# Two-layer transformer trunk with mixed attention, adaptive modulation and squared-ReLU MLP

A Trainium2 kernel in raw Bass, and a series of changes to it. Each change is traced through the code, then its result is given.

The kernel runs `DEPTH` = 2 layers over 512 tokens, with `X` kept in SBUF and the weights streamed through a ring of 8 slabs. Most matmul operands are split into a high and a low part, and `three` adds three products in PSUM. Attention is a software pipeline over 64 units, four query tiles for each of 16 heads: the tensor engine scores, transposes and forms the PV product, the vector engine takes maxima, reciprocals and low parts, the scalar engine does the exponentials and high parts, and Pool normalises `prob`. The tensor, vector and scalar engines run the same step index with their own lags, Pool runs over the units, and counting semaphores such as `scored`, `maxed`, `exped`, `normed`, `pt_ready`, `pv_done` and `y_ready` order the reuse of banks and slots. The sync engine loads slabs and the bias `band` under `slab_free`, `maxed` and `head_ready`.

## The inputs

The reference program's inputs, by name, type and shape:

~~~text
x: float32 [1, 512, 1024]
c: float32 [1, 1024]
w_ada: float32 [2, 1024, 6144]
b_ada: float32 [2, 6144]
w_in: float32 [2, 1024, 2208]
mla_q_norm: float32 [2, 384]
mla_w_uq: float32 [2, 384, 384]
mla_kv_norm: float32 [2, 256]
mla_w_ukv: float32 [2, 256, 512]
gqa_q_norm: float32 [2, 64]
gqa_k_norm: float32 [2, 64]
rel_bias: float32 [32, 4]
w_o: float32 [2, 1024, 1024]
ln1_g: float32 [2, 1024]
ln1_b: float32 [2, 1024]
w1: float32 [2, 1024, 4096]
w2: float32 [2, 4096, 1024]
ln2_g: float32 [2, 1024]
ln2_b: float32 [2, 1024]
~~~

## The kernel

This version passes the check below. Parts that the changes do not touch are left out, as marked.

~~~python
import concourse.bass as bass
from concourse import mybir
from contextlib import ExitStack
import numpy as np
D = 1024
S = 512
DEPTH = 2
P = 128
KT = D // P
TT = S // P
HD = 64
FF = 4 * D
GROUPS = FF // 512
RQ, RKV, NOPE, ROPE = 384, 256, 64, 32
ALPHA = (2 * DEPTH) ** 0.25
EPS = 1e-6
SC_A = HD ** -0.5
SC_B = (NOPE + ROPE) ** -0.5
RING = 8
CHUNKS = [("w_in", 1440, 384), ("w_in", 1824, 384), ("w_in", 768, 384), ("w_in", 1152, 288),
          ("w_in", 512, 256), ("w_in", 0, 512), ("w_o", 0, 512), ("w_o", 512, 512)]
C_QA, C_QKV, B_CQ, B_CKV, A_V, A_QK, WO0, WO1 = range(8)
WO_ORDER = [4, 5, 6, 7, 0, 1, 2, 3]
PRE = 8 * len(CHUNKS)
SLABS = PRE + 16 * GROUPS
NBLK = 12
AHEAD = 4
OWN = NBLK - AHEAD
ADA_LOADS = {7: [0], 8: [1], 13: [2], 17: [3], 24: [4], 26: [5], 38: [6], 42: [7], 47: [8], 49: [9], 52: [10],
             55: [11, 12, 13], 58: [14], 60: [15]}
JOBS = [("ln0", 4, 0), ("ln1", 4, 0), ("cqa", 4, 0), ("cqkv", 4, 0), ("bcq", 4, 0), ("bckv", 4, 0),
# ... lines 32 to 34 left out
JOB = {name: i for i, (name, _, _) in enumerate(JOBS)}
READY = {"ln0": 4, "ln1": 4, "tc": 4, "tk": 4, "tkv": 3, "uq": 4, "uk": 2, "bv": 4, "ln2": 4, "ln3": 4}
A_PRE = sum(a for _, a, _ in JOBS)
D_PRE = sum(d for _, _, d in JOBS)
A_LAYER = A_PRE + 4 * (GROUPS - 1) + AHEAD
D_LAYER = D_PRE + 8 * GROUPS
B_LAYER = sum(READY.values())
HEADS = [("C", h) for h in range(8)] + [("A", h) for h in range(4)] + [("B", h) for h in range(4)]
NH = len(HEADS)
KV = [i // 4 if i < 8 else i - 6 for i in range(NH)]
NKV = KV[-1] + 1
UNITS = NH * TT
T_LAG, LO_LAG, PV_LAG = 3, 4, 6
ATT_STEPS = UNITS + PV_LAG + 1
OUT_AT = [(4 + h // 2, h % 2) if m == "C" else (h // 2, h % 2) if m == "A" else (2 + h // 2, h % 2)
          for m, h in HEADS]
def a_before(name):
    return sum(a for _, a, _ in JOBS[:JOB[name]])
def d_before(name):
    return sum(d for _, _, d in JOBS[:JOB[name]])
def ready_before(name):
    return sum(READY.get(n, 0) for n, _, _ in JOBS[:JOB[name]])
def trunk(nc, t_in, out, scratch):
    F32, F32R = mybir.dt.float32, mybir.dt.float32r
    ALU, ACT, AX = mybir.AluOpType, mybir.ActivationFunctionType, mybir.AxisListType
    with ExitStack() as ctx:
        usable = nc.sbuf_usable_end - nc.sbuf_base - 1024
        arena = ctx.enter_context(nc.sbuf_tensor("arena", [P, usable // 4], F32))
# ... lines 63 to 66 left out
        def keep(name, shape, dt=F32):
            n = int(np.prod(shape[1:])) * 4
            n = -(-n // 32) * 32
            t = nc.alloc_sbuf_tensor_at(name, list(shape), dt, offset=cursor[0])
            cursor[0] += n
            return t
        X = keep("X", [P, TT, D])
# ... lines 74 to 94 left out
        stats = keep("stats", [P, TT, 12])
        mv = keep("mv", [P, TT, 8])
        msq = keep("msq", [P, TT, 16])
        rms = keep("rms", [P, TT, 16])
        mhalf = keep("mhalf", [P, 16])
        smax = keep("smax", [P, 4, 4])
        tmp = keep("tmp", [P, 2, S])
        u0 = cursor[0]
        def over(name, shape, at, dt=F32):
            n = int(np.prod(shape[1:])) * 4
            assert u0 + at + n <= nc.sbuf_usable_end, (name, u0 + at + n, nc.sbuf_usable_end)
            return nc.alloc_sbuf_tensor_at(name, list(shape), dt, offset=u0 + at)
        qkA = over("qkA", [P, 4, S], 0)
        qC = over("qC", [P, 4, S], 8192)
        kC = over("kC", [P, S], 16384)
        qB = over("qB", [P, 4, S], 18432)
        kB = over("kB", [P, 4, S], 26624)
        vA = over("vA", [P, TT, 256], 34816)
        vB = over("vB", [P, TT, 256], 38912)
        vC = over("vC", [P, TT, 128], 43008)
        q_hi = over("q_hi", [P, 2, S], 45056, F32R)
        q_lo = over("q_lo", [P, 2, S], 49152, F32R)
        k_hi = over("k_hi", [P, 2, S], 53248, F32R)
        k_lo = over("k_lo", [P, 2, S], 57344, F32R)
        v_hi = over("v_hi", [P, 2, TT, HD], 61440, F32R)
        v_lo = over("v_lo", [P, 2, TT, HD], 63488, F32R)
        pt_hi = over("pt_hi", [P, 2, TT, 256], 65536, F32R)
        pt_lo = over("pt_lo", [P, 2, TT, 256], 73728, F32R)
        prob = over("prob", [P, 4, S], 81920)
        band = over("band", [P, 896], 90112)
        ckv = over("ckv", [P, TT, 288], 0)
        cst = over("cst", [P, TT, 640], 18432)
        rt1 = over("rt1", [P, 512], 28672)
        rt2 = over("rt2", [P, 512], 30720)
        rsq = over("rsq", [P, TT, 640], 45056)
        sq_cq = over("sq_cq", [P, TT, RQ], 55296)
# ... lines 131 to 150 left out
        bank = [ctx.enter_context(nc.psum_tensor(f"bank{i}", [P, 512], F32)) for i in range(8)]
        def banks(job):
            return bank[4:] if job % 2 else bank[:4]
        def t_bank(u):
            return bank[(3, 4, 7)[u % 3]]
        def sem(name):
            return ctx.enter_context(nc.semaphore(name))
# ... lines 158 to 179 left out
        scored, maxed, exped, summed, normed, transposed, pt_hi_done, pt_ready, pv_done, y_hi_done, y_ready = map(
            sem, ("scored", "maxed", "exped", "summed", "normed", "transposed", "pt_hi_done", "pt_ready",
                  "pv_done", "y_hi_done", "y_ready"))
        relu_done, h2_ready, acc_zero = sem("relu_done"), sem("h2_ready"), sem("acc_zero")
        var_ready, rstd_ready, shift_ready = sem("var_ready"), sem("rstd_ready"), sem("shift_ready")
        dve_step, pool_step = sem("dve_step"), sem("pool_step")
        passed = sem("passed")
        f32 = lambda ap: ap.bitcast(F32)
        def wait_apart(engine, semaphore, value):
            engine.wait_ge(semaphore, value)
            engine.sem_inc(passed, 1)
        MV_MEAN, MV_VAR, MV_VE, MV_RSTD, MV_SHIFT = range(5)
        block = ctx.enter_context(nc.Block())
        @block.sync
        def _(sp):
            sp.dma_start(c_col[:, 0, :], t_in["c_col"]).then_inc(c_in, 16)
            sp.dma_start(rel[:, :], t_in["rel_bias"]).then_inc(rel_in, 16)
            def ada_load(lay, col, half):
                src = t_in["w_ada"][lay, 512 * half:512 * half + 512, col].rearrange("(k p) n -> p k n", p=P)
                sp.dma_start(ada_w[:, half, :, :], src).then_inc(ada_in[half], 16)
                if half == 0:
                    sp.dma_start(ada_b[0:1, :], t_in["b_ada"][lay, :, col]).then_inc(ada_in[0], 16)
            sp.wait_ge(setup_pool, 1)
            for n in range(2 * AHEAD):
# ... lines 204 to 211 left out
                if n == 2 * AHEAD - 1:
                    sp.dma_start(ropeT[:, :, :], t_in["ropeT"]).then_inc(const_in, 16)
                    sp.dma_start(ropeK[:, :, :, :], t_in["ropeK"]).then_inc(const_in, 16)
            def slab(dst_slot, src, at):
                wait_apart(sp, slab_free, at)
                sp.dma_start(slab_raw[:, dst_slot, 0:src.shape[-1]], src).then_inc(slab_in[dst_slot], 16)
            with sp.Fori(0, DEPTH) as l:
                for i in range(PRE):
# ... lines 220 to 237 left out
                    if i == 55:
                        for h in range(4):
                            if h == 0:
                                wait_apart(sp, bank_ready, l * B_LAYER + ready_before("wo0"))
                                wait_apart(sp, head_ready, l * NH + 1)
                            else:
                                wait_apart(sp, maxed, l * UNITS + 4 * (8 + h))
                            src = bass.AP(tensor=scratch.tensor, offset=scratch.offset + h * P * 1024 + 127,
                                          ap=[[1023, P], [1, 896]])
                            sp.dma_start(band[:, :], src).then_inc(band_in, 16)
                wait_apart(sp, y_ready, l * NH + NH)
                sp.dma_start(lnrow[:, 0, :], t_in["ln_rows"][l, 0:1, :].broadcast_to([P, D])).then_inc(ln_in, 16)
                sp.dma_start(lnrow[:, 1, :], t_in["ln_rows"][l, 1:2, :].broadcast_to([P, D])).then_inc(ln_in, 16)
                def w1_slabs(g, at, slot):
                    for k in range(8):
                        slab(slot + k, t_in["w1"][l, k * P:(k + 1) * P, bass.ds(g * 512, 512)], at + k)
                def w2_slabs(g, at, slot):
                    for j in range(2):
                        for f in range(4):
                            slab(slot + 4 * j + f, t_in["w2"][l, bass.ds(g * 512 + f * P, P), 512 * j:512 * j + 512],
                                 at + 4 * j + f)
                w1_slabs(0, l * SLABS + PRE + 1, 0)
                nxt = sp.snap(1 - l)
                def ahead(b, half):
                    wait_apart(sp, ada_half, l * 2 * NBLK + b * 2 + (2 * NBLK + half - 1))
                    ada_load(nxt, bass.ds(b * 512, 512), half)
                with sp.Fori(0, GROUPS // 2 - 1) as it:
# ... lines 265 to 286 left out
        def _(pool):
            steps = [0]
            def step(ins):
                ins.then_inc(pool_step, 1)
                steps[0] += 1
                return steps[0]
            pool.sem_inc(ln_in, 1)
            pool.memset(ada_b[:, :], 0.0).then_inc(setup_pool, 1)
            pool.memset(ones[:, :], 1.0).then_inc(setup_pool, 1)
            pool.memset(mhalf[:, :], -0.5).then_inc(setup_pool, 1)
            pool.wait_ge(setup_pool, 3)
            pool.affine_select(out=ident[:, :], in_=ones[:, :], compare_op=ALU.is_equal, fill=0.0, base=0,
                               pattern=[[-1, P]], channel_multiplier=1).then_inc(setup_pool, 1)
            pool.memset(lnrow[:, 0, :], 1.0).then_inc(setup_pool, 1)
            pool.memset(lnrow[:, 1, :], 0.0).then_inc(setup_pool, 1)
            pool.wait_ge(setup_pool, 6)
            PER = 2 * TT + TT + 2 * TT + 2 * TT + 2 + 4
            with pool.Fori(0, DEPTH) as l:
                steps[0] = 0
                def after(n):
                    pool.wait_ge(pool_step, l * PER + n)
                def affine(which, tokens_read, rows):
                    pool.wait_ge(bank_ready, tokens_read)
                    if which == 0:
                        pool.wait_ge(ln_in, l * 64 + 1)
                    else:
                        pool.wait_ge(ln_in, l * 64 + 33)
                    for t in range(TT):
                        n = step(pool.tensor_tensor(X[:, t, :], X[:, t, :], lnrow[:, 0, :], ALU.mult))
                        after(n)
                        pool.tensor_tensor(X[:, t, :], X[:, t, :], lnrow[:, 1, :], ALU.add).then_inc(x_ready, 1)
                def inv_sqrt(dst, src, n, out_sem):
                    after(step(pool.tensor_scalar(dst, src, EPS, 1.0, ALU.add, ALU.mult)))
                    pool.tensor_tensor(dst, dst, mhalf[:, 0:n], ALU.pow).then_inc(out_sem, 1)
                affine(0, l * B_LAYER + 8, 0)
                for t in range(TT):
                    wait_apart(pool, cms_done, l * TT + t + 1)
                    inv_sqrt(rms[:, t, 0:10], msq[:, t, 0:10], 10, crstd_done)
                for n in range(2 * TT):
                    wait_apart(pool, bms_done, l * 8 + n + 1)
                    j = 10 + n // TT
                    inv_sqrt(rms[:, n % TT, j:j + 1], msq[:, n % TT, j:j + 1], 1, brstd_done)
                for u in range(UNITS):
                    wait_apart(pool, summed, l * UNITS + u + 1)
                    p = prob[:, u % 4, :]
                    pool.tensor_scalar(p, p, smax[:, u % 4, 2:3], 1.0, ALU.mult, ALU.mult).then_inc(normed, 1)
                for t in range(TT):
                    wait_apart(pool, var_ready, l * 8 + t + 1)
                    inv_sqrt(mv[:, t, MV_RSTD:MV_RSTD + 1], mv[:, t, MV_VAR:MV_VAR + 1], 1, rstd_ready)
                affine(1, l * B_LAYER + B_LAYER, 1)
                pool.memset(acc[:, :, :], 0.0).then_inc(acc_zero, 1)
                for t in range(2, TT):
                    wait_apart(pool, x_ready, l * 8 + 4 + t + 1)
                    step(pool.tensor_scalar(X[:, t, :], X[:, t, :], ALPHA, 1.0, ALU.mult, ALU.mult))
                pool.wait_ge(evac_dve, l * D_LAYER + D_LAYER - 8)
                for j in range(2):
# ... lines 343 to 358 left out
            pool.tensor_tensor(X[:, 0, :], X[:, 0, :], lnrow[:, 0, :], ALU.mult).then_inc(pool_step, 1)
            pool.wait_ge(pool_step, DEPTH * PER + 1)
            pool.tensor_tensor(X[:, 0, :], X[:, 0, :], lnrow[:, 1, :], ALU.add).then_inc(x_ready, 1)
        @block.scalar
        def _(act):
            act.wait_ge(c_in, 16)
            act.activation(c_col[:, 1, :], c_col[:, 0, :], ACT.Exp, scale=-1.0).then_inc(setup_act, 1)
            for b in range(AHEAD):
                act.wait_ge(mod_ready, b + 1)
                act.activation(mod_a[:, 4 * b:4 * b + 4], bank[b][:, 0:4], ACT.Copy,
                               bias=float(b >= 2)).then_inc(setup_act, 1)
            act.wait_ge(setup_dve, 2 + 4)
            act.dma_start(scratch.rearrange("h p n -> p h n"), frow[:, :, :]).then_inc(band_out, 16)
            act.wait_ge(x_in, 16)
            act.sem_inc(xhat_ready, 8)
            with act.Fori(0, DEPTH) as l:
                def split(i, lay, slot, width):
                    act.wait_ge(slab_in[slot], (l * (SLABS // RING) + i // RING + 1) * 16 if isinstance(i, int)
                                else i)
                    act.activation(slab_hi[:, slot, 0:width], slab_raw[:, slot, 0:width], ACT.Copy
                                   ).then_inc(slab_hi_done, 1)
                def evac(dst, src, **kw):
                    act.activation(dst, src, ACT.Copy, **kw).then_inc(evac_act, 1)
# ... lines 382 to 392 left out
                def slab_job_done(chunk):
                    act.wait_ge(slab_free, l * SLABS + RING + 8 * (chunk + 1))
                def ada_evac(job, n):
                    for b in range(2):
                        act.wait_ge(mod_ready, l * NBLK + AHEAD + n + b + 1)
                        src = banks(JOB[job])[b]
                        if n in (0, 6):
                            evac(gate[:, n // 6, 512 * b:512 * b + 512], src[:, :], bias=1.0)
                        else:
                            c = 4 * (n - 2 + b)
                            evac(mod_m[:, c:c + 4], src[:, 0:4], bias=float(n == 4))
# ... lines 404 to 511 left out
                def v_src(i):
                    m, h = HEADS[i]
                    if m == "C":
                        return vC[:, :, 64 * (h // 4):64 * (h // 4) + 64]
                    return (vA if m == "A" else vB)[:, :, 64 * h:64 * h + 64]
                def prepare_head(i):
                    m, h = HEADS[i]
                    new = i == 0 or KV[i] != KV[i - 1]
                    s, ks = i % 2, KV[i] % 2
                    if i >= 2:
                        act.wait_ge(scored, l * UNITS + 4 * (i - 1))
                    if m == "B":
                        act.activation(k_hi[0:96, ks, :], kB[0:96, h, :], ACT.Copy)
                        act.activation(q_hi[0:96, s, :], qB[0:96, h, :], ACT.Copy).then_inc(head_hi, 1)
                        return
                    if m == "C":
                        qs, ksrc, kp = qC[:, h // 2, :], kC[:, :], 64 * (h // 4)
                    else:
                        qs, ksrc, kp = qkA[:, h // 2, :], qkA[:, 2 + h // 2, :], 64 * (h % 2)
                    qp = 64 * (h % 2)
                    if new:
                        for to in (kp, 64 - kp):
                            act.activation(k_hi[to:to + 64, ks, :], ksrc[kp:kp + 64, :], ACT.Copy)
                    act.activation(q_hi[qp:qp + 64, s, :], qs[qp:qp + 64, :], ACT.Copy).then_inc(head_hi, 1)
                act.wait_ge(evac_act, l * A_LAYER + a_before("wo0"))
                act.wait_ge(evac_dve, l * D_LAYER + d_before("wo0"))
                act.wait_ge(bank_ready, l * B_LAYER + ready_before("wo0"))
                prepare_head(0)
                for s in range(ATT_STEPS):
                    if s < UNITS:
                        m, _ = HEADS[s // TT]
                        act.wait_ge(maxed, l * UNITS + s + 1)
                        if s >= 4:
                            act.wait_ge(transposed, l * UNITS + s - 3)
                        src = prob[:, s % 4, :] if m == "A" else bank[s % 3][:, :]
                        act.activation(prob[:, s % 4, :], src, ACT.Exp, bias=smax[:, s % 4, 0:1],
                                       accum_out=smax[:, s % 4, 1:2]).then_inc(exped, 1)
                    u = s - T_LAG
                    if 0 <= u < UNITS:
                        act.wait_ge(transposed, l * UNITS + u + 1)
                        half = u // 2
                        if half >= 2 and u % 2 == 0:
                            act.wait_ge(pv_done, l * (UNITS // 2) + half - 1)
                        act.activation(pt_hi[:, half % 2, :, (u % 2) * P:(u % 2) * P + P],
                                       t_bank(u)[:, :].rearrange("p (k q) -> p k q", k=TT), ACT.Copy
                                       ).then_inc(pt_hi_done, 1)
                    i = s // TT
                    if s % TT == 1 and 2 <= i:
                        j = i - 2
                        act.wait_ge(pv_done, l * (UNITS // 2) + 2 * (j + 1))
                        kt, hf = OUT_AT[j]
                        act.activation(hT_hi[64 * hf:64 * hf + 64, kt, :], bank[5 + j % 2][0:64, :], ACT.Copy
                                       ).then_inc(y_hi_done, 1)
                    if s % TT == 0 and i + 1 < NH:
                        prepare_head(i + 1)
                    if s % TT == 2 and i < NH and (i == 0 or KV[i] != KV[i - 1]):
                        if i >= 2:
                            act.wait_ge(pv_done, l * (UNITS // 2) + 2 * (i - 1))
                        act.activation(v_hi[:, KV[i] % 2, :, :], v_src(i), ACT.Copy).then_inc(v_hi_done, 1)
                def normalise(n, t):
                    act.wait_ge(shift_ready, l * 8 + 4 * n + t + 1)
                    for j in range(2):
                        xs = X[:, t, 512 * j:512 * j + 512]
                        act.activation(xs, xs, ACT.Identity, scale=mv[:, t, MV_RSTD:MV_RSTD + 1],
                                       bias=mv[:, t, MV_SHIFT:MV_SHIFT + 1]).then_inc(xhat_ready, 1)
                for i in range(56, 64):
                    split(i, l, i % RING, 512)
# ... lines 579 to 591 left out
                ROUND = (PRE + 8) // RING
# ... lines 593 to 620 left out
                def mod_evac(b, src):
                    act.wait_ge(mod_ready, l * NBLK + b + (NBLK + 1))
                    act.activation(mod_a[:, bass.ds(b * 4, 4)], src[:, 0:4], ACT.Copy).then_inc(evac_act, 1)
# ... lines 624 to 633 left out
        def _(dve):
# ... lines 635 to 643 left out
            SETUP_STEPS = 2 + AHEAD * 6
            def ada_piece(k, slot):
                dst = ada_sum[:, slot, :]
                return dve.scalar_tensor_tensor(
                    out=dst, in0=ada_w[:, k // 4, k % 4, :], scalar=c_col[:, 1, k:k + 1],
                    in1=ada_b[:, :] if k == 0 else dst, op0=ALU.mult, op1=ALU.add)
# ... lines 650 to 669 left out
            PER = DVE_STEPS
            with dve.Fori(0, DEPTH) as l:
                steps[0] = 0
                def now():
                    return l * PER + (SETUP_STEPS + steps[0])
                def step(ins):
                    ins.then_inc(dve_step, 1)
                    steps[0] += 1
                def settle():
                    dve.wait_ge(dve_step, now())
                def split(i, width, slot=None, at=None):
                    slot = i % RING
                    dve.wait_ge(slab_hi_done, l * SLABS + i + 1)
                    dve.tensor_tensor(slab_lo[:, slot, 0:width], slab_raw[:, slot, 0:width],
                                      f32(slab_hi[:, slot, 0:width]), ALU.subtract).then_inc(slab_lo_done, 1)
                def split_tmp(job, which):
                    for b in range(4):
                        k = b + (4 if job in ("ln1", "ln3") else 0)
                        dve.wait_ge(evac_act, l * A_LAYER + a_before(job) + b + 1)
                        step(dve.tensor_copy(hT_hi[:, k, :], tmp[:, k % 2, :]))
                        settle()
                        dve.tensor_tensor(hT_lo[:, k, :], tmp[:, k % 2, :], f32(hT_hi[:, k, :]), ALU.subtract
                                          ).then_inc(ht_ready, 1)
# ... lines 693 to 733 left out
                def scale_c(t, n, col, r):
                    r1 = rt1[:, 0:64 * n].rearrange("p (n d) -> p n d", n=n)
                    xs = cst[:, t, col:col + 64 * n].rearrange("p (n d) -> p n d", n=n)
                    return dve.tensor_tensor(xs, r1, rms[:, t, r:r + n].unsqueeze(2).broadcast_to([P, n, HD]), ALU.mult)
# ... lines 738 to 776 left out
                for b in range(3):
                    dve.wait_ge(bT_hi_done, l * 5 + b + 1)
                    dve.scalar_tensor_tensor(out=cqT_lo[:, b, :], in0=banks(JOB["tk"])[1 + b][:, :],
                                             scalar=colpack[:, 32 + b:33 + b], in1=f32(cqT_hi[:, b, :]),
                                             op0=ALU.mult, op1=ALU.subtract).then_inc(evac_dve, 1)
                for k in range(6):
                    split(40 + k, 512)
                    ada(3, k)
                for b in range(2):
                    dve.wait_ge(bT_hi_done, l * 5 + 3 + b + 1)
                    dve.scalar_tensor_tensor(out=ckvT_lo[:, b, :], in0=banks(JOB["tkv"])[b][:, :],
                                             scalar=colpack[:, 35 + b:36 + b], in1=f32(ckvT_hi[:, b, :]),
                                             op0=ALU.mult, op1=ALU.subtract).then_inc(evac_dve, 1)
                for k in range(6, 8):
                    split(40 + k, 512)
# ... lines 792 to 805 left out
                for h in range(4):
                    ins = dve.tensor_tensor(qB[64:96, h, :], tmp[32 * h:32 * h + 32, 0, :],
                                            tmp[32 * h:32 * h + 32, 1, :], ALU.add)
                step(ins)
                def v_src(i):
                    m, h = HEADS[i]
                    if m == "C":
                        return vC[:, :, 64 * (h // 4):64 * (h // 4) + 64]
                    return (vA if m == "A" else vB)[:, :, 64 * h:64 * h + 64]
                def prepare_head(i):
                    m, h = HEADS[i]
                    new = i == 0 or KV[i] != KV[i - 1]
                    s, ks = i % 2, KV[i] % 2
                    dve.wait_ge(head_hi, l * NH + i + 1)
                    if m == "B":
                        dve.tensor_tensor(k_lo[0:96, ks, :], kB[0:96, h, :], f32(k_hi[0:96, ks, :]), ALU.subtract)
                        dve.tensor_tensor(q_lo[0:96, s, :], qB[0:96, h, :], f32(q_hi[0:96, s, :]), ALU.subtract
                                          ).then_inc(head_ready, 1)
                        return
                    if m == "C":
                        qs, ksrc, kp = qC[:, h // 2, :], kC[:, :], 64 * (h // 4)
                    else:
                        qs, ksrc, kp = qkA[:, h // 2, :], qkA[:, 2 + h // 2, :], 64 * (h % 2)
                    qp = 64 * (h % 2)
                    if new:
                        for to in (kp, 64 - kp):
                            dve.tensor_tensor(k_lo[to:to + 64, ks, :], ksrc[kp:kp + 64, :],
                                              f32(k_hi[kp:kp + 64, ks, :]), ALU.subtract)
                    dve.tensor_tensor(q_hi[64 - qp:128 - qp, s, :], qs[qp:qp + 64, :],
                                      f32(q_hi[qp:qp + 64, s, :]), ALU.subtract).then_inc(head_ready, 1)
                prepare_head(0)
                for s in range(ATT_STEPS):
                    if s < UNITS:
                        m, h = HEADS[s // TT]
                        dve.wait_ge(scored, l * UNITS + s + 1)
                        if s >= 4:
                            dve.wait_ge(exped, l * UNITS + s - 3)
                        if m == "A":
                            qt = s % TT
                            if qt == 0:
                                dve.wait_ge(band_in, (l * 4 + h + 1) * 16)
                            wait_apart(dve, transposed, l * UNITS + s - 3)
                            step(dve.tensor_tensor_reduce(prob[:, s % 4, :], bank[s % 3][:, :],
                                                          band[:, 384 - P * qt:896 - P * qt], 1.0, -3.0e38,
                                                          ALU.add, ALU.max, smax[:, s % 4, 3:4]))
                            settle()
                            dve.tensor_scalar(smax[:, s % 4, 0:1], smax[:, s % 4, 3:4], -1.0, None, ALU.mult
                                              ).then_inc(maxed, 1)
                        else:
                            dve.tensor_reduce(smax[:, s % 4, 0:1], bank[s % 3][:, :], AX.X, ALU.max, negate=True
                                              ).then_inc(maxed, 1)
                    u = s - 1
                    if 0 <= u < UNITS:
                        dve.wait_ge(exped, l * UNITS + u + 1)
                        if u >= 4:
                            dve.wait_ge(normed, l * UNITS + u - 3)
                        dve.reciprocal(smax[:, u % 4, 2:3], smax[:, u % 4, 1:2]).then_inc(summed, 1)
                    u = s - LO_LAG
                    if 0 <= u < UNITS:
                        half = u // 2
                        dve.wait_ge(pt_hi_done, l * UNITS + u + 1)
                        cols = slice((u % 2) * P, (u % 2) * P + P)
                        dve.tensor_tensor(pt_lo[:, half % 2, :, cols],
                                          t_bank(u)[:, :].rearrange("p (k q) -> p k q", k=TT),
                                          f32(pt_hi[:, half % 2, :, cols]), ALU.subtract).then_inc(pt_ready, 1)
                    i = s // TT
                    if s % TT == 2 and 2 <= i:
                        j = i - 2
                        dve.wait_ge(y_hi_done, l * NH + j + 1)
                        kt, hf = OUT_AT[j]
                        dve.tensor_tensor(hT_lo[64 * hf:64 * hf + 64, kt, :], bank[5 + j % 2][0:64, :],
                                          f32(hT_hi[64 * hf:64 * hf + 64, kt, :]), ALU.subtract).then_inc(y_ready, 1)
                    if s % TT == 1 and i + 1 < NH:
                        prepare_head(i + 1)
                    if s % TT == 3 and i < NH and (i == 0 or KV[i] != KV[i - 1]):
                        dve.wait_ge(v_hi_done, l * NKV + KV[i] + 1)
                        dve.tensor_tensor(v_lo[:, KV[i] % 2, :, :], v_src(i), f32(v_hi[:, KV[i] % 2, :, :]),
                                          ALU.subtract).then_inc(v_ready, 1)
                def evac_at(n, j, t):
                    return l * D_LAYER + ((d_before("wo0") if n == 0 else D_LAYER - 8) + 4 * j + t)
                def residual(set_, n, j, t):
                    xs = X[:, t, 512 * j:512 * j + 512]
                    dve.tensor_tensor(tmp[:, t % 2, :], set_[t][:, :], gate[:, n, 512 * j:512 * j + 512],
                                      ALU.mult).then_inc(evac_dve, 1)
                    dve.wait_ge(evac_dve, evac_at(n, j, t) + 1)
                    step(dve.scalar_tensor_tensor(out=xs, in0=xs, scalar=ALPHA if n == 0 else 1.0,
                                                  in1=tmp[:, t % 2, :], op0=ALU.mult, op1=ALU.add))
                    settle()
                    step(dve.bn_stats(stats[:, t, 6 * j:6 * j + 6], xs))
                def moments(t):
                    wait_apart(dve, dve_step, now())
                    dve.bn_aggr(mv[:, t, 0:2], stats[:, t, :].rearrange("p (c s) -> p c s", c=2)).then_inc(var_ready, 1)
                def tile_ready(n, t, done_at):
                    if t < TT - 1:
                        dve.wait_ge(tile_done, l * 6 + 3 * n + t + 1)
                    else:
                        dve.wait_ge(slab_free, done_at)
                def shift(n, t):
                    dve.wait_ge(rstd_ready, l * 8 + 4 * n + t + 1)
                    dve.tensor_scalar(mv[:, t, MV_SHIFT:MV_SHIFT + 1], mv[:, t, 0:1], mv[:, t, MV_RSTD:MV_RSTD + 1],
                                      -1.0, ALU.mult, ALU.mult).then_inc(shift_ready, 1)
# ... lines 907 to 930 left out
                for i in range(70, 72):
                    split(i, 512)
                def split_at(slot, at):
                    dve.wait_ge(slab_hi_done, at)
                    dve.tensor_tensor(slab_lo[:, slot, :], slab_raw[:, slot, :], f32(slab_hi[:, slot, :]),
                                      ALU.subtract).then_inc(slab_lo_done, 1)
                def square_relu(u, f, at):
                    dve.wait_ge(evac_act, at)
                    step_g(dve.tensor_tensor(sqr[:, f % 2, :], relu[:, f % 2, :], relu[:, f % 2, :], ALU.mult))
                    step_g(dve.tensor_copy(h2_hi[:, u, f, :], sqr[:, f % 2, :]))
                    dve.tensor_tensor(h2_lo[:, u, f, :], sqr[:, f % 2, :], f32(h2_hi[:, u, f, :]), ALU.subtract
                                      ).then_inc(h2_ready, 1)
                group_steps = [0, 0]
                def step_g(ins):
                    ins.then_inc(dve_step, 1)
                    group_steps[0] += 1
                    dve.wait_ge(dve_step, l * PER + group_steps[1] + (SETUP_STEPS + steps[0] + group_steps[0]))
                for k in range(4):
                    split_at(k, l * SLABS + (PRE + 8 + k + 1))
# ... lines 950 to 955 left out
                def add_up(set_, j, gm, done):
                    dve.wait_ge(slab_free, done)
                    for t in range(TT):
                        dst = acc[:, t, 512 * j:512 * j + 512]
                        dve.tensor_tensor(dst, set_[t][:, :], dst, ALU.add).then_inc(evac_dve, 1)
# ... lines 961 to 971 left out
                GS = 3 + 8
# ... lines 973 to 1037 left out
            for t in range(1, TT):
                dve.wait_ge(xhat_ready, DEPTH * 16 + 2 * t + 2)
                dve.tensor_tensor(X[:, t, :], X[:, t, :], lnrow[:, 0, :], ALU.mult).then_inc(dve_step, 1)
                dve.wait_ge(dve_step, DEPTH * PER + SETUP_STEPS + t)
                dve.tensor_tensor(X[:, t, :], X[:, t, :], lnrow[:, 1, :], ALU.add).then_inc(out_ready, 1)
        @block.tensor
        def _(pe):
            pe.sem_inc(slab_free, RING)
            pe.wait_ge(setup_pool, 4)
            def mod_cols(dst, src):
                for c in range(4):
                    ins = pe.matmul(dst[:, c:c + 1], src[:, P * c:P * c + P], ones[:, 0:1], start=True, stop=True)
                ins.then_inc(mod_ready, 1)
# ... lines 1051 to 1060 left out
            with pe.Fori(0, DEPTH) as l:
                def free_after(job):
                    j = JOB[job]
                    a = a_before(job) - (JOBS[j - 1][1] if j >= 1 else 0)
                    d = d_before(job) - (JOBS[j - 1][2] if j >= 1 else 0)
                    if a:
                        pe.wait_ge(evac_act, l * A_LAYER + a)
                    if d:
                        pe.wait_ge(evac_dve, l * D_LAYER + d)
                def three(dst, a_hi, a_lo, w_hi, w_lo, first, last):
                    pe.matmul(dst, a_hi, w_hi, start=first, stop=False)
                    pe.matmul(dst, a_hi, w_lo, start=False, stop=False)
                    return pe.matmul(dst, a_lo, w_hi, start=False, stop=last)
                def slab_ready(at):
                    pe.wait_ge(slab_hi_done, at)
                    pe.wait_ge(slab_lo_done, at)
                def by_token(set_, slot, width, a_hi, a_lo, first, last):
                    for t in range(TT):
                        ins = three(set_[t][:, 0:width], a_hi[:, t * P:(t + 1) * P], a_lo[:, t * P:(t + 1) * P],
                                    slab_hi[:, slot, 0:width], slab_lo[:, slot, 0:width], first, last)
                    ins.then_inc(slab_free, 1)
                def by_column(set_, slot, a_hi, a_lo, first, last):
                    for c in range(4):
                        ins = three(set_[c][:, :], slab_hi[:, slot, c * P:(c + 1) * P],
                                    slab_lo[:, slot, c * P:(c + 1) * P], a_hi, a_lo, first, last)
                    ins.then_inc(slab_free, 1)
                def transpose_x(job, which):
                    free_after(job)
                    k0 = 4 if job in ("ln1", "ln3") else 0
                    for b in range(4):
                        for t in range(TT):
                            if b == 0:
                                pe.wait_ge(xhat_ready, l * 16 + 8 * which + 2 * t + (2 if k0 else 1))
                            ins = pe.transpose(banks(JOB[job])[b][:, t * P:(t + 1) * P],
                                               X[:, t, (k0 + b) * P:(k0 + b + 1) * P], ident[:, :])
                        ins.then_inc(bank_ready, 1)
                def chunk_job(job, chunk, width):
                    free_after(job)
                    for k in range(8):
                        kt = WO_ORDER[k] if chunk >= WO0 else k
                        i = 8 * chunk + k
                        if chunk == 0:
                            pe.wait_ge(ht_ready, l * 16 + k + 1)
                        slab_ready(l * SLABS + i + 1)
                        if chunk == A_QK:
                            by_column(banks(JOB[job]), k, hT_hi[:, kt, :], hT_lo[:, kt, :], k == 0, k == 7)
                        else:
                            by_token(banks(JOB[job]), k, width, hT_hi[:, kt, :], hT_lo[:, kt, :], k == 0, k == 7)
# ... lines 1109 to 1119 left out
                def ada_job(job, n):
                    free_after(job)
                    for b in range(2):
                        pe.wait_ge(ada_half, l * 2 * NBLK + 2 * (AHEAD + n + b) + 2)
                        src, dst = ada_sum[:, (n + b) % 4, :], banks(JOB[job])[b]
                        if n in (0, 6):
                            pe.matmul(dst[:, :], ones[:, :], src, start=True, stop=True).then_inc(mod_ready, 1)
                        else:
                            mod_cols(dst, src)
# ... lines 1129 to 1192 left out
                def score(u):
                    i, qt = divmod(u, TT)
                    m, _ = HEADS[i]
                    if qt == 0:
                        pe.wait_ge(head_ready, l * NH + i + 1)
                    if u >= 3:
                        pe.wait_ge(exped, l * UNITS + u - 2)
                    dst = bank[u % 3][:, :]
                    q = slice(qt * P, qt * P + P)
# ... lines 1202 to 1209 left out
                for s in range(ATT_STEPS):
                    if s < UNITS:
                        score(s)
                    u = s - T_LAG
                    if 0 <= u < UNITS:
                        pe.wait_ge(normed, l * UNITS + u + 1)
                        if u >= 3:
                            pe.wait_ge(pt_ready, l * UNITS + u - 2)
                        for k in range(TT):
                            ins = pe.transpose(t_bank(u)[:, k * P:(k + 1) * P], prob[:, u % 4, k * P:(k + 1) * P],
                                               ident[:, :])
                        ins.then_inc(transposed, 1)
                    half, odd = divmod(s - PV_LAG, 2)
                    if s >= PV_LAG and not odd and half < UNITS // 2:
                        i = half // 2
                        pe.wait_ge(pt_ready, l * UNITS + 2 * half + 2)
                        pe.wait_ge(v_ready, l * NKV + KV[i] + 1)
                        if half % 2 == 0 and i >= 2:
                            pe.wait_ge(y_ready, l * NH + i - 1)
                        dst = bank[5 + i % 2][0:64, (half % 2) * 256:(half % 2) * 256 + 256]
                        vs, ps = KV[i] % 2, half % 2
                        for k in range(TT):
                            ins = three(dst, v_hi[:, vs, k, :], v_lo[:, vs, k, :], pt_hi[:, ps, k, :], pt_lo[:, ps, k, :],
                                        k == 0, k == TT - 1)
                        ins.then_inc(pv_done, 1)
                pe.wait_ge(y_ready, l * NH + NH)
                chunk_job("wo0", WO0, 512)
                free_after("wo1")
                by_tile(banks(JOB["wo1"]), [(k, l * SLABS + 8 * WO1 + k + 1, hT_hi[:, WO_ORDER[k], :],
                                             hT_lo[:, WO_ORDER[k], :]) for k in range(8)], tile_done)
                ada_job("ad3", 6)
# ... lines 1241 to 1248 left out
                def ada_ahead(b, dst):
                    pe.wait_ge(ada_half, l * 2 * NBLK + b * 2 + (2 * NBLK + 2))
                    mod_cols(dst, ada_sum[:, 0, :])
                def w2_half(set_, gm, u, j, at, mod=None):
                    for f in range(4):
                        slab_ready(at + f + 1)
# ... lines 1255 to 1287 left out
DVE_STEPS = 233
def _tables():
    f = np.float32
    tok = np.arange(S)
    def ang(pos, dim):
        inv = f(10000.0) ** (-np.arange(0, dim, 2, dtype=f) / f(dim))
        return (pos.astype(f)[:, None] * inv[None, :]).astype(f)
    def rot(a):
        c, s = np.cos(a).astype(f), np.sin(a).astype(f)
        return np.concatenate([c, c], -1), np.concatenate([-s, s], -1)
# ... lines 1298 to 1304 left out
    ropeT = np.stack([np.tile(cb.T, (4, 1)), np.tile(sb_.T, (4, 1))], 1) * f(SC_B)
# ... lines 1306 to 1314 left out
def kernel(x, c, w_ada, b_ada, w_in, mla_q_norm, mla_w_uq, mla_kv_norm, mla_w_ukv, gqa_q_norm, gqa_k_norm,
# ... lines 1316 to 1341 left out
    for name, a in arrays.items():
        a = np.ascontiguousarray(a)
        maps[f"in_{name}"] = a
        t_in[name] = nc.dram_tensor(f"in_{name}", a.shape, mybir.dt.from_np(a.dtype), kind="ExternalInput").ap()
    out = nc.dram_tensor("out_x", (S, D), mybir.dt.float32, kind="ExternalOutput").ap()
    scratch = nc.dram_tensor("bias_rows", (4, P, 1024), mybir.dt.float32).ap()
# ... lines 1348 to 1351 left out
~~~

## The check

Each version is built for the chip and then run in the instruction-level simulator with its race detector on. The run must end, and the outputs must be finite and agree with the reference within bounds. A version can fail by a data race (a PSUM bank conflict among them), a semaphore race, a deadlock, NaN or inf, wrong values, a read of memory that it has not written, or a refusal by the build. The simulator fills memory that was never written with NaN and refuses most reads of bytes that still belong to an earlier tile.

## Change 1, to the kernel above

~~~diff
--- before.py
+++ after.py
@@ -877,7 +877,8 @@
                                           f32(hT_hi[64 * hf:64 * hf + 64, kt, :]), ALU.subtract).then_inc(y_ready, 1)
                     if s % TT == 1 and i + 1 < NH:
                         prepare_head(i + 1)
-                    if s % TT == 3 and i < NH and (i == 0 or KV[i] != KV[i - 1]):
+                    i -= 1
+                    if s % TT == 0 and 0 <= i < NH and (i == 0 or KV[i] != KV[i - 1]):
                         dve.wait_ge(v_hi_done, l * NKV + KV[i] + 1)
                         dve.tensor_tensor(v_lo[:, KV[i] % 2, :, :], v_src(i), f32(v_hi[:, KV[i] % 2, :, :]),
                                           ALU.subtract).then_inc(v_ready, 1)
@@ -1220,18 +1221,20 @@
                                                ident[:, :])
                         ins.then_inc(transposed, 1)
                     half, odd = divmod(s - PV_LAG, 2)
-                    if s >= PV_LAG and not odd and half < UNITS // 2:
+                    if 0 <= half < UNITS // 2:
                         i = half // 2
-                        pe.wait_ge(pt_ready, l * UNITS + 2 * half + 2)
-                        pe.wait_ge(v_ready, l * NKV + KV[i] + 1)
-                        if half % 2 == 0 and i >= 2:
-                            pe.wait_ge(y_ready, l * NH + i - 1)
+                        if not odd:
+                            pe.wait_ge(pt_ready, l * UNITS + 2 * half + 2)
+                            pe.wait_ge(v_ready, l * NKV + KV[i] + 1)
+                            if half % 2 == 0 and i >= 2:
+                                pe.wait_ge(y_ready, l * NH + i - 1)
                         dst = bank[5 + i % 2][0:64, (half % 2) * 256:(half % 2) * 256 + 256]
                         vs, ps = KV[i] % 2, half % 2
-                        for k in range(TT):
+                        for k in (2 * odd, 2 * odd + 1):
                             ins = three(dst, v_hi[:, vs, k, :], v_lo[:, vs, k, :], pt_hi[:, ps, k, :], pt_lo[:, ps, k, :],
                                         k == 0, k == TT - 1)
-                        ins.then_inc(pv_done, 1)
+                        if odd:
+                            ins.then_inc(pv_done, 1)
                 pe.wait_ge(y_ready, l * NH + NH)
                 chunk_job("wo0", WO0, 512)
                 free_after("wo1")
~~~

The six-matmul halves of each PV product are issued over two consecutive steps on the tensor engine, with `pv_done` raised after the second, and the vector engine writes `v_lo` one step later. Two things are to be checked: whether every wait on `pv_done` can still be met without a cycle among the engines, and whether `v_lo` is written before the first product of its head reads it.

Product `half` now starts at tensor step 6 + 2·half with k = 0, 1 and ends at step 7 + 2·half with k = 2, 3, where `pv_done` rises; no wait guards the odd part. The scalar engine waits on `pv_done` three times. The `pt_hi` copy at step 2·half + 3 needs product half − 2, ending at tensor step 2·half + 3. The `hT_hi` copy at step 4j + 9 needs product 2j + 1, ending at step 4j + 9. The `v_hi` copy at step 4i + 2 needs product 2i − 3, ending at step 4i + 1. Tensor step s itself needs vector work up to step s − 1 and scalar work up to s − 2, so no wait points forward. The last product ends at step 69 of 71.

`v_lo` of head i is written at vector step 4i + 4, after `v_hi_done` from scalar step 4i + 2. The first product of head i stands at tensor step 4i + 6 behind `pe.wait_ge(v_ready, l * NKV + KV[i] + 1)`. Head 15 is served at step 64, and `0 <= i` excludes step 0. All ten `v_ready` increments occur, each ahead of its reader.

Verdict: it passes the check.

Result: the version passed the check.

## Change 2, to the kernel above

~~~diff
--- before.py
+++ after.py
@@ -44,8 +44,9 @@
 KV = [i // 4 if i < 8 else i - 6 for i in range(NH)]
 NKV = KV[-1] + 1
 UNITS = NH * TT
-T_LAG, LO_LAG, PV_LAG = 3, 4, 6
-ATT_STEPS = UNITS + PV_LAG + 1
+T_LAG, LO_LAG, PV_LAG = 4, 5, 7
+ATT_STEPS = UNITS + 8
+PROBS = 5
 OUT_AT = [(4 + h // 2, h % 2) if m == "C" else (h // 2, h % 2) if m == "A" else (2 + h // 2, h % 2)
           for m, h in HEADS]
 def a_before(name):
@@ -98,6 +99,7 @@
         rms = keep("rms", [P, TT, 16])
         mhalf = keep("mhalf", [P, 16])
         smax = keep("smax", [P, 4, 4])
+        tmp_at = cursor[0]
         tmp = keep("tmp", [P, 2, S])
         u0 = cursor[0]
         def over(name, shape, at, dt=F32):
@@ -120,8 +122,8 @@
         v_lo = over("v_lo", [P, 2, TT, HD], 63488, F32R)
         pt_hi = over("pt_hi", [P, 2, TT, 256], 65536, F32R)
         pt_lo = over("pt_lo", [P, 2, TT, 256], 73728, F32R)
-        prob = over("prob", [P, 4, S], 81920)
-        band = over("band", [P, 896], 90112)
+        prob = over("prob", [P, PROBS, S], 81920)
+        band = over("band", [P, 896], tmp_at - u0)
         ckv = over("ckv", [P, TT, 288], 0)
         cst = over("cst", [P, TT, 640], 18432)
         rt1 = over("rt1", [P, 512], 28672)
@@ -328,7 +330,7 @@
                     inv_sqrt(rms[:, n % TT, j:j + 1], msq[:, n % TT, j:j + 1], 1, brstd_done)
                 for u in range(UNITS):
                     wait_apart(pool, summed, l * UNITS + u + 1)
-                    p = prob[:, u % 4, :]
+                    p = prob[:, u % PROBS, :]
                     pool.tensor_scalar(p, p, smax[:, u % 4, 2:3], 1.0, ALU.mult, ALU.mult).then_inc(normed, 1)
                 for t in range(TT):
                     wait_apart(pool, var_ready, l * 8 + t + 1)
@@ -541,10 +543,10 @@
                     if s < UNITS:
                         m, _ = HEADS[s // TT]
                         act.wait_ge(maxed, l * UNITS + s + 1)
-                        if s >= 4:
-                            act.wait_ge(transposed, l * UNITS + s - 3)
-                        src = prob[:, s % 4, :] if m == "A" else bank[s % 3][:, :]
-                        act.activation(prob[:, s % 4, :], src, ACT.Exp, bias=smax[:, s % 4, 0:1],
+                        if s >= PROBS:
+                            act.wait_ge(transposed, l * UNITS + s - (PROBS - 1))
+                        src = prob[:, s % PROBS, :] if m == "A" else bank[s % 3][:, :]
+                        act.activation(prob[:, s % PROBS, :], src, ACT.Exp, bias=smax[:, s % 4, 0:1],
                                        accum_out=smax[:, s % 4, 1:2]).then_inc(exped, 1)
                     u = s - T_LAG
                     if 0 <= u < UNITS:
@@ -844,8 +846,8 @@
                             qt = s % TT
                             if qt == 0:
                                 dve.wait_ge(band_in, (l * 4 + h + 1) * 16)
-                            wait_apart(dve, transposed, l * UNITS + s - 3)
-                            step(dve.tensor_tensor_reduce(prob[:, s % 4, :], bank[s % 3][:, :],
+                            wait_apart(dve, transposed, l * UNITS + s - (PROBS - 1))
+                            step(dve.tensor_tensor_reduce(prob[:, s % PROBS, :], bank[s % 3][:, :],
                                                           band[:, 384 - P * qt:896 - P * qt], 1.0, -3.0e38,
                                                           ALU.add, ALU.max, smax[:, s % 4, 3:4]))
                             settle()
@@ -1216,7 +1218,7 @@
                         if u >= 3:
                             pe.wait_ge(pt_ready, l * UNITS + u - 2)
                         for k in range(TT):
-                            ins = pe.transpose(t_bank(u)[:, k * P:(k + 1) * P], prob[:, u % 4, k * P:(k + 1) * P],
+                            ins = pe.transpose(t_bank(u)[:, k * P:(k + 1) * P], prob[:, u % PROBS, k * P:(k + 1) * P],
                                                ident[:, :])
                         ins.then_inc(transposed, 1)
                     half, odd = divmod(s - PV_LAG, 2)
~~~

The change lengthens the attention lags by one step, gives `prob` five slots through `PROBS`, and places `band` over `tmp`. Two things are to be checked: whether each slot of `smax`, still four deep, is read for the last time before a later unit overwrites it, and whether every use of `tmp` is ordered against the loads and reads of `band`.

A unit v uses slot v % 4 of `smax`. Column 0 is rewritten by the maximum of unit v + 4, which waits `exped` ≥ v + 1, so the exponential of v has read it. Column 1 is rewritten by the exponential of v + 4 after `maxed` ≥ v + 5. The reciprocal of v stands ahead of that maximum on VectorE's queue, strict FIFO by the Trainium skill's page "PSUM — Partial Sum Buffer". Column 2 is rewritten by the reciprocal of v + 4 after `normed` ≥ v + 1, Pool's last read. None of these waits uses a lag. A slot of `prob` is rewritten for unit v + 5 after `transposed` ≥ v + 1. Product 31 falls at tensor step 69 and the last `y_ready` at vector step 70, both inside `range(72)`.

`band` takes 3584 of the 4096 bytes of `tmp`. Its first load waits `head_ready`, raised behind the vector engine's `split_tmp` and `qB` reads and after `head_hi`, which follows the scalar wait for `a_before("wo0")` evacuations. Loads 1 to 3 wait `maxed` ≥ 36, 40 and 44, the ends of the preceding heads' reads. Head 11 waits for the fourth load, so none is outstanding when `residual` writes `tmp` after the loop, and each of those reads is followed by a `settle()`, which waits for it.

Verdict: it passes the check.

Result: the version passed the check.

## Change 3, to the kernel above

~~~diff
--- before.py
+++ after.py
@@ -43,6 +43,7 @@
 NH = len(HEADS)
 KV = [i // 4 if i < 8 else i - 6 for i in range(NH)]
 NKV = KV[-1] + 1
+LOW_PARTS = [2 if m == "B" else 3 if i == 0 or KV[i] != KV[i - 1] else 1 for i, (m, _) in enumerate(HEADS)]
 UNITS = NH * TT
 T_LAG, LO_LAG, PV_LAG = 3, 4, 6
 ATT_STEPS = UNITS + PV_LAG + 1
@@ -189,6 +190,25 @@
             engine.wait_ge(semaphore, value)
             engine.sem_inc(passed, 1)
         MV_MEAN, MV_VAR, MV_VE, MV_RSTD, MV_SHIFT = range(5)
+        def head_low_parts(engine, i):
+            m, h = HEADS[i]
+            new = i == 0 or KV[i] != KV[i - 1]
+            s, ks = i % 2, KV[i] % 2
+            if m == "B":
+                yield engine.tensor_tensor(k_lo[0:96, ks, :], kB[0:96, h, :], f32(k_hi[0:96, ks, :]), ALU.subtract)
+                yield engine.tensor_tensor(q_lo[0:96, s, :], qB[0:96, h, :], f32(q_hi[0:96, s, :]), ALU.subtract)
+                return
+            if m == "C":
+                qs, ksrc, kp = qC[:, h // 2, :], kC[:, :], 64 * (h // 4)
+            else:
+                qs, ksrc, kp = qkA[:, h // 2, :], qkA[:, 2 + h // 2, :], 64 * (h % 2)
+            qp = 64 * (h % 2)
+            if new:
+                for to in (kp, 64 - kp):
+                    yield engine.tensor_tensor(k_lo[to:to + 64, ks, :], ksrc[kp:kp + 64, :],
+                                               f32(k_hi[kp:kp + 64, ks, :]), ALU.subtract)
+            yield engine.tensor_tensor(q_hi[64 - qp:128 - qp, s, :], qs[qp:qp + 64, :],
+                                       f32(q_hi[qp:qp + 64, s, :]), ALU.subtract)
         block = ctx.enter_context(nc.Block())
         @block.sync
         def _(sp):
@@ -300,7 +320,7 @@
             pool.memset(lnrow[:, 0, :], 1.0).then_inc(setup_pool, 1)
             pool.memset(lnrow[:, 1, :], 0.0).then_inc(setup_pool, 1)
             pool.wait_ge(setup_pool, 6)
-            PER = 2 * TT + TT + 2 * TT + 2 * TT + 2 + 4
+            PER = 2 * TT + TT + 2 * TT + 2 * TT + 2 + 4 + sum(LOW_PARTS[1:]) - (NH - 1)
             with pool.Fori(0, DEPTH) as l:
                 steps[0] = 0
                 def after(n):
@@ -318,6 +338,13 @@
                 def inv_sqrt(dst, src, n, out_sem):
                     after(step(pool.tensor_scalar(dst, src, EPS, 1.0, ALU.add, ALU.mult)))
                     pool.tensor_tensor(dst, dst, mhalf[:, 0:n], ALU.pow).then_inc(out_sem, 1)
+                def low_part(i, parts, at):
+                    ins = next(parts)
+                    if at == LOW_PARTS[i] - 1:
+                        ins.then_inc(head_ready, 1)
+                        pool.wait_ge(head_ready, l * NH + i + 1)
+                    else:
+                        after(step(ins))
                 affine(0, l * B_LAYER + 8, 0)
                 for t in range(TT):
                     wait_apart(pool, cms_done, l * TT + t + 1)
@@ -326,10 +353,23 @@
                     wait_apart(pool, bms_done, l * 8 + n + 1)
                     j = 10 + n // TT
                     inv_sqrt(rms[:, n % TT, j:j + 1], msq[:, n % TT, j:j + 1], 1, brstd_done)
+                pool.wait_ge(head_ready, l * NH + 1)
+                pool.wait_ge(head_hi, l * NH + 2)
+                parts = head_low_parts(pool, 1)
+                for at in range(LOW_PARTS[1]):
+                    low_part(1, parts, at)
                 for u in range(UNITS):
                     wait_apart(pool, summed, l * UNITS + u + 1)
                     p = prob[:, u % 4, :]
                     pool.tensor_scalar(p, p, smax[:, u % 4, 2:3], 1.0, ALU.mult, ALU.mult).then_inc(normed, 1)
+                    i, at = divmod(u + 1, TT)
+                    if i and i + 1 < NH:
+                        if at == 0:
+                            pool.wait_ge(head_hi, l * NH + i + 2)
+                            parts = head_low_parts(pool, i + 1)
+                        if at < LOW_PARTS[i + 1]:
+                            pool.wait_ge(normed, l * UNITS + u + 1)
+                            low_part(i + 1, parts, at)
                 for t in range(TT):
                     wait_apart(pool, var_ready, l * 8 + t + 1)
                     inv_sqrt(mv[:, t, MV_RSTD:MV_RSTD + 1], mv[:, t, MV_VAR:MV_VAR + 1], 1, rstd_ready)
@@ -875,8 +915,6 @@
                         kt, hf = OUT_AT[j]
                         dve.tensor_tensor(hT_lo[64 * hf:64 * hf + 64, kt, :], bank[5 + j % 2][0:64, :],
                                           f32(hT_hi[64 * hf:64 * hf + 64, kt, :]), ALU.subtract).then_inc(y_ready, 1)
-                    if s % TT == 1 and i + 1 < NH:
-                        prepare_head(i + 1)
                     if s % TT == 3 and i < NH and (i == 0 or KV[i] != KV[i - 1]):
                         dve.wait_ge(v_hi_done, l * NKV + KV[i] + 1)
                         dve.tensor_tensor(v_lo[:, KV[i] % 2, :, :], v_src(i), f32(v_hi[:, KV[i] % 2, :, :]),
~~~

The low-part subtractions of every head after the first move from the vector engine to Pool, interleaved with its normalising of `prob`, and `PER` grows accordingly. Two things are to be checked: whether Pool's waits on `head_hi` and `summed` can always be met while the tensor engine waits on `head_ready`, and whether `PER` equals the `pool_step` increments Pool makes in one layer.

Before its units Pool waits for `head_hi` of head 1, raised in scalar step 0, which needs only head 0, made ready by the vector engine. Later the wait for head i + 1 follows unit 4i − 1. The scalar engine raises it in step 4i, which needs tensor step 4i. That step's transposes need `normed` of unit 4i − 3, and its score needs head i, whose last part Pool issues no later than after unit 4i − 3. `summed` of units 4i and 4i + 1 needs no more than tensor steps 4i + 1 and 4i + 2, whose transposes need units 4i − 2 and 4i − 1. The third part comes after unit 4i + 1, and the tensor engine asks for head i + 1 in step 4i + 4. Pool never waits behind its own later work.

`LOW_PARTS` is 3,1,1,1,3,1,1,1,3,3,3,3,2,2,2,2, and the entries after the first sum to 29. The last part of each of 15 heads raises `head_ready`, so `step` runs 14 more times, and `PER` grows from 34 to 48, the same 14. `head_ready` receives 1 + 15 = `NH` increments per layer.

Verdict: it passes the check.

Result: the version passed the check.

## Change 4, on top of change 1

~~~diff
--- before.py
+++ after.py
@@ -45,7 +45,7 @@
 NKV = KV[-1] + 1
 UNITS = NH * TT
 T_LAG, LO_LAG, PV_LAG = 3, 4, 6
-ATT_STEPS = UNITS + PV_LAG + 1
+ATT_STEPS = UNITS + 8
 OUT_AT = [(4 + h // 2, h % 2) if m == "C" else (h // 2, h % 2) if m == "A" else (2 + h // 2, h % 2)
           for m, h in HEADS]
 def a_before(name):
@@ -556,7 +556,7 @@
                                        t_bank(u)[:, :].rearrange("p (k q) -> p k q", k=TT), ACT.Copy
                                        ).then_inc(pt_hi_done, 1)
                     i = s // TT
-                    if s % TT == 1 and 2 <= i:
+                    if s % TT == 2 and 2 <= i:
                         j = i - 2
                         act.wait_ge(pv_done, l * (UNITS // 2) + 2 * (j + 1))
                         kt, hf = OUT_AT[j]
@@ -564,7 +564,7 @@
                                        ).then_inc(y_hi_done, 1)
                     if s % TT == 0 and i + 1 < NH:
                         prepare_head(i + 1)
-                    if s % TT == 2 and i < NH and (i == 0 or KV[i] != KV[i - 1]):
+                    if s % TT == 3 and i < NH and (i == 0 or KV[i] != KV[i - 1]):
                         if i >= 2:
                             act.wait_ge(pv_done, l * (UNITS // 2) + 2 * (i - 1))
                         act.activation(v_hi[:, KV[i] % 2, :, :], v_src(i), ACT.Copy).then_inc(v_hi_done, 1)
@@ -869,7 +869,7 @@
                                           t_bank(u)[:, :].rearrange("p (k q) -> p k q", k=TT),
                                           f32(pt_hi[:, half % 2, :, cols]), ALU.subtract).then_inc(pt_ready, 1)
                     i = s // TT
-                    if s % TT == 2 and 2 <= i:
+                    if s % TT == 3 and 2 <= i:
                         j = i - 2
                         dve.wait_ge(y_hi_done, l * NH + j + 1)
                         kt, hf = OUT_AT[j]
@@ -877,8 +877,7 @@
                                           f32(hT_hi[64 * hf:64 * hf + 64, kt, :]), ALU.subtract).then_inc(y_ready, 1)
                     if s % TT == 1 and i + 1 < NH:
                         prepare_head(i + 1)
-                    i -= 1
-                    if s % TT == 0 and 0 <= i < NH and (i == 0 or KV[i] != KV[i - 1]):
+                    if s % TT == 3 and i < NH and (i == 0 or KV[i] != KV[i - 1]):
                         dve.wait_ge(v_hi_done, l * NKV + KV[i] + 1)
                         dve.tensor_tensor(v_lo[:, KV[i] % 2, :, :], v_src(i), f32(v_hi[:, KV[i] % 2, :, :]),
                                           ALU.subtract).then_inc(v_ready, 1)
~~~

The copies into `hT_hi` and `v_hi` and the subtraction into `hT_lo` move one step later, `v_lo` is written at `s % TT == 3`, and `ATT_STEPS` becomes `UNITS + 8`. Two things are to be checked: whether the last head's `y_ready` increment falls inside `range(ATT_STEPS)`, and whether the vector engine's waits on `y_hi_done` and `v_hi_done` in one step can be met without a cycle.

For the last head, j = 15 and `s // TT` is 17. The tensor engine ends product 31 at step 69, the scalar copy into `hT_hi` falls at step 70, and the subtraction that raises `y_ready` falls at step 71. `range(ATT_STEPS)` now ends at 71, so sixteen increments are made and `pe.wait_ge(y_ready, l * NH + NH)` is met.

After its `pt_lo` subtraction, vector step 4i + 3 waits for `y_hi_done` of head i − 2, raised in scalar step 4i + 2 after product 2i − 3, which ends at tensor step 4i + 1. It then waits for `v_hi_done`, raised in scalar step 4i + 3. From vector step 4i + 3 that scalar step needs only `maxed` of unit 4i + 3, issued at the head of the same vector step. From the tensor engine it needs step 4i + 3, which ends product 2i − 2. That step needs `normed` of unit 4i and `pt_ready` of unit 4i − 3, both fed by vector step 4i + 1. Head i's first product, at tensor step 4i + 6, asks for `v_ready` and `y_ready` from vector step 4i + 3, three steps earlier. No circle exists.

Verdict: it passes the check.

Result: the version passed the check.

## Change 5, to the kernel above

~~~diff
--- before.py
+++ after.py
@@ -556,7 +556,7 @@
                                        t_bank(u)[:, :].rearrange("p (k q) -> p k q", k=TT), ACT.Copy
                                        ).then_inc(pt_hi_done, 1)
                     i = s // TT
-                    if s % TT == 1 and 2 <= i:
+                    if s % TT == 2 and 2 <= i:
                         j = i - 2
                         act.wait_ge(pv_done, l * (UNITS // 2) + 2 * (j + 1))
                         kt, hf = OUT_AT[j]
@@ -869,7 +869,7 @@
                                           t_bank(u)[:, :].rearrange("p (k q) -> p k q", k=TT),
                                           f32(pt_hi[:, half % 2, :, cols]), ALU.subtract).then_inc(pt_ready, 1)
                     i = s // TT
-                    if s % TT == 2 and 2 <= i:
+                    if s % TT == 3 and 2 <= i:
                         j = i - 2
                         dve.wait_ge(y_hi_done, l * NH + j + 1)
                         kt, hf = OUT_AT[j]
~~~

The scalar engine's copy into `hT_hi` moves to `s % TT == 2`, and the vector engine's subtraction into `hT_lo` moves to `s % TT == 3`. Two things are to be checked: whether the tensor engine's wait on `y_ready` before it reuses `bank[5 + i % 2]` can still be met, and whether both instructions for the last head fall inside `range(ATT_STEPS)`.

Head i starts in `bank[5 + i % 2]` at tensor step 4i + 6 and waits for `y_ready` of heads 0 to i − 2. The last product of head i − 2 is number 2i − 3, at tensor step 4i. Its copy is now at scalar step 4i + 2 and its subtraction at vector step 4i + 3, both before step 4i + 6. These waits hold.

For the last head `s // TT` is 17. The scalar copy falls at step 70, the last of `range(71)`. The subtraction falls at 4·17 + 3 = 71, outside it, so `y_ready` ends layer 0 at 15.

After its loop the tensor engine stops at `pe.wait_ge(y_ready, l * NH + NH)`, which needs 16. `chunk_job("wo0", WO0, 512)` behind it never releases slab 48, so the sync engine waits on `slab_free` and cannot load slab 56 into slot 0. The scalar engine's `split` of slab 56 waits on `slab_in[0]`. The vector engine waits on `slab_hi_done`, so it cannot reach the next layer's loop, the only place that raises `y_ready`, and Pool gets no `var_ready`. The circle is closed.

Verdict: it deadlocks.

Result: the version deadlocked.

~~~text
DeadlockException: Deadlock detected!
simulate(): machine quiescent with 18 timeline(s) still parked — deadlock:
  core 0 I-10720: parked on DeviceAcquire { device: Engine { engine: DVE, component: WAIT_STAGE }, role: OTHER, parts: DeviceParts { mask: 65535, mode: 0 } }
  core 0 I-2189: parked on SemWait { wait: SyncWait { sync_type: semaphore, id: 171, ant_name: Some("var_ready"), wait_mode: sem_ge_reg, wait_value: None, wait_reg: Some("Pool_tmp_1798") }, receive_overhead_ns: 8 }
  core 0 I-3419: parked on SemWait { wait: SyncWait { sync_type: semaphore, id: 108, ant_name: Some("slab_in0"), wait_mode: sem_ge_reg, wait_value: None, wait_reg: Some("Activation_tmp_3416") }, receive_overhead_ns: 8 }
[cut]
~~~
